# A change to a kernel

A Trainium2 kernel in raw Bass. Each change is traced through the code before it is run; then its result is given, and at the end why.

## The inputs

From the reference program:

~~~python
D_MODEL = 1024
BATCH = 1
SEQ = 256
DEPTH = 1
N_HEADS_A = 8
HEAD_DIM = 64
WIDTH_A = N_HEADS_A * HEAD_DIM
IDX_HEADS = 8
IDX_DIM = 64
TOPK_MAX = 256
N_HEADS_B = 8
WIDTH_B = N_HEADS_B * HEAD_DIM
N_BUCKETS = 32
MAX_DISTANCE = 128
PEER_HEADS = 8
N_KEYS = 128
N_EXPERTS = N_KEYS * N_KEYS
PEER_QDIM = 256
PEER_HALF = PEER_QDIM // 2
PEER_TOPK = 16
Q_BLOCK = 128
TOK_CHUNK = 128
EPS = 1e-6
IN_SPLIT_SIZES = (WIDTH_A, WIDTH_A, WIDTH_A,
                  IDX_HEADS * IDX_DIM, IDX_DIM, IDX_HEADS,
                  WIDTH_B, WIDTH_B, WIDTH_B,
                  D_MODEL, D_MODEL)
IN_WIDTH = 3 * WIDTH_A + IDX_HEADS * IDX_DIM + IDX_DIM + IDX_HEADS + 3 * WIDTH_B + 2 * D_MODEL
MEM_LEN = 256
CONV_CH = D_MODEL // 4
MOBA_WIDTH = D_MODEL // 2
N_MOBA_HEADS = MOBA_WIDTH // HEAD_DIM
GLA_WIDTH = D_MODEL // 4
N_GLA_HEADS = 4
GLA_DV = GLA_WIDTH // N_GLA_HEADS
GLA_DK = GLA_DV // 2
GLA_KEY_WIDTH = N_GLA_HEADS * GLA_DK
GLA_GATE_RANK = 16
GLA_CHUNK = 64
def setup_inputs(seed=0):
    out = dict(first_inputs(seed))
    for name, value in second_inputs(seed + 1).items():
        if name != "x":
            out[name + "_2"] = value
    return out
def setup_inputs(seed=0):
    import zlib
    import numpy as np
    out = dict(_drawn_inputs(seed))
    spreads = {}
    factors = {'b_ada': 3.869,
     'norm1_g': 3.13,
     'norm2_g': 2.907,
     'sc_conv_b_2': 6.102,
     'gla_b_gate_2': 8.0,
     'gla_norm_g_2': 4.015,
     'norm_xattn_g_2': 8.0,
     'norm_mem_g_2': 7.302,
     'ffn_conv_b_2': 23.552,
     'norm_ffn_g_2': 8.0}
    for name, (base, spread) in spreads.items():
        noise = np.random.default_rng([zlib.crc32(name.encode()), seed]).standard_normal(out[name].shape)
        drawn = base * np.exp(spread * noise) if base else spread * noise
        out[name] = __import__('jax').numpy.asarray(drawn.astype(out[name].dtype))
    for name, factor in factors.items():
        out[name] = (out[name] * factor).astype(out[name].dtype)
    return out
~~~

## The kernel

This version passes the check below. Parts that the changes do not touch are left out, as marked.

~~~python
import math
from contextlib import ExitStack
import numpy as np
import concourse.bass as bass
from concourse import mybir
from concourse.alu_op_type import AluOpType as ALU
ACT = mybir.ActivationFunctionType
F32 = mybir.dt.float32
U32 = mybir.dt.uint32
F32R = mybir.dt.float32r
AX = mybir.AxisListType.X
T = 256
# ... lines 13 to 19 left out
class Port:
# ... lines 21 to 23 left out
    def wait_ge(self, sem, v):
        if self.met.get(id(sem), 0) < v:
            self.e.wait_ge(sem, v)
            self.met[id(sem)] = v
class Tally:
    def __init__(self, sem):
        self.sem = sem
        self.n = 0
    def up(self, ins):
        ins.then_inc(self.sem, 1)
        self.n += 1
        return self.n
# ... lines 36 to 38 left out
    def start(self, steps):
        self.left.append(steps)
# ... lines 41 to 49 left out
def tri3(ap, n):
    return ap.rearrange("p (a b) -> p a b", a=n)
class Plan:
    def __init__(self):
        self.units = []
        self.part = {}
        self.at = {}
    def add(self, name, n, where, kind="split"):
# ... lines 58 to 64 left out
        turn, last, uses = {}, {}, {}
        self.slot, self.use, self.slot_prev = [0] * n, [0] * n, [None] * n
# ... lines 67 to 72 left out
    def buffers(self, ring_of, lead_of, late):
# ... lines 74 to 76 left out
        last, at, hi, raw = {}, {}, 0, 0
        order, newest, before = {}, None, ()
# ... lines 79 to 152 left out
def stream_plan():
    P = Plan()
    P.add("w_ada", 16, "far", "raw")
    for nm, k in [("w_qi", 4), ("w_ki", 1), ("w_wi", 1), ("w_qb", 4), ("w_kb", 4), ("w_vb", 4)]:
        P.add(nm, k, "far")
    for nm, k in [("w_qa", 4), ("w_ka", 4), ("w_va", 4), ("w_g", 16), ("w_pb", 4)]:
        for _ in range(k):
            P.add(nm, 1, "far")
            P.add("w_ada", 1, "far", "raw")
    P.add("w_pa", 4, "far")
    P.add("w_o", 8, "far")
    P.add("w_pq", 16, "four")
# ... lines 165 to 172 stand in the diff
    ring4, ring3, ring7 = tuple(range(4)), tuple(range(3)), tuple(range(7))
    def ring_of(i):
        return ring7 if i >= UP0 else ring3 if i >= PA0 else ring4
    def lead_of(i):
        return 0 if i < QI0 - 1 else 3 if i < PA0 else 2 if i < UP0 else 6
    P.buffers(ring_of, lead_of, {QI0 + 2: QI0 + 1})
    first = [P.at[nm, j] for nm in ("w_pq", "w2_xq", "w_up") for j in range(2)]
    XV0, O0, DN6 = P.at["w2_xv", 0], P.at["w2_o", 0], P.at["w_dn", 6]
# ... lines 181 to 185 left out
        if XV0 <= i < XV0 + 4:
            return i != XV0 + 2
        return (PQ0 <= i < U0 + TB0 and i % 2 == 0) or (i >= U0 + TB0 and i % 3 == 0)
    P.lows(on_pool)
    P.products(
        [("lin", "w_qi", 4, 8), ("one", "w_ki"), ("one", "w_wi"), ("lin", "w_qb", 4, 8), ("lin", "w_kb", 4, 8), ("nat", "w_vb", 512),
         ("lin", "w_qa", 4, 8), ("lin", "w_ka", 4, 8), ("nat", "w_va", 512), ("lin", "w_g", 16, 8), ("lin", "w_pb", 8, 4),
# ... lines 193 to 206 stand in the diff
    out, n = {}, 0
    for name, blocks in [e[:2] for e in EVAC] + [("w_up", 22)]:
        ring = RINGS.get(name, (0, 1))
        for p in range(blocks):
            out[name, p] = ring[n % len(ring)]
            n += 1
    return out
def attention_banks():
    out, n = {}, 0
    for it in range(4):
        out[16 + it, "s"], out[16 + it, "t"] = 4 + it, it % 2
    for i0, items in ((0, 8), (8, 8)):
        for s in range(items + 2):
            for it, what in ((s, "s"), (s - 2, "t")):
                if 0 <= it < items:
# ... lines 222 to 228 stand in the diff
SUMS = (8, 3, 3, 1, 3, 8, 3)
def square_row(q, k):
    return ROW[k % 4] if q in (0, 3, 5) or k == 0 else (3, 4, 0)[(k - 1) % 3]
def adds_before(q):
    return sum(ADDS[:q])
def sums_before(q):
    return sum(SUMS[:q])
# ... lines 236 to 250 left out
def build(nc, A, out, scratch, x_kept):
    with ExitStack() as ctx:
        V, S, G, TE, SP = nc.vector, nc.scalar, nc.gpsimd, nc.tensor, nc.sync
        P = stream_plan()
# ... lines 255 to 257 left out
        def sb(name, shape, dt=F32, where=ctx):
            return where.enter_context(nc.sbuf_tensor(name, shape, dt))
        def sem(name):
# ... lines 261 to 264 left out
        H = sb("H", [128, 2, 8, T], F32R)
# ... lines 266 to 271 left out
        banks = [ctx.enter_context(nc.psum_tensor(f"bank{i}", [128, 512], F32)) for i in range(8)]
# ... lines 273 to 280 left out
        with ExitStack() as ph:
# ... lines 282 to 284 left out
            rt = sb("rt", [128, 3, 256], where=ph)
        far2 = sb("far2", [128, 6, UNIT])
        with ExitStack() as ph:
# ... lines 288 to 290 left out
            sc_g = sb("sc_g", [128, 1792], where=ph)
# ... lines 292 to 295 left out
        def pieces(t, *sizes):
            at, got = 0, []
# ... lines 298 to 334 left out
        xkT, xv, bmm, mqT, mkT, mv, ccT, uT, ctmp, gqk, goT, gv, lrT, sc_b, gt = pieces(
# ... lines 336 to 339 left out
        uv = tri3(uT, 2)
# ... lines 341 to 349 left out
        def vec(name, j, n=1):
            o = VO[name] + j
            return vecs[:, o:o + n]
        slot_in = [sem(f"slot_in{i}") for i in range(13)]
        vecs_in, cst_in, x_in, oh_in, rb_in, sk_in, mem_in, bmm_in, wg_in, bg_in, gc_in = (
            sem(n) for n in ("vecs_in", "cst_in", "x_in", "oh_in", "rb_in", "sk_in", "mem_in", "bmm_in", "wg_in", "bg_in", "gc_in"))
        skew_out, skew_in, y_out = sem("skew_out"), sem("skew_in"), sem("y_out")
        hi_done, lo_v, lo_g, pe_done, ev_a, ev_v = (sem(n) for n in ("hi_done", "lo_v", "lo_g", "pe_done", "ev_a", "ev_v"))
        cond_done, ada_done, ada_sum, mod_done, mod_prep = (sem(n) for n in ("cond_done", "ada_done", "ada_sum", "mod_done", "mod_prep"))
        sq_done, sq_add, sq_sum, rt_done, nw_done, r_done, n_t, n_hi, n_lo, n_keep = (
            sem(n) for n in ("sq_done", "sq_add", "sq_sum", "rt_done", "nw_done", "r_done", "n_t", "n_hi", "n_lo", "n_keep"))
        c_half, c_eps = sem("c_half"), sem("c_eps")
        gf_done, s2_sum, s2_cp, z_done, kp_done = (sem(n) for n in ("gf_done", "s2_sum", "s2_cp", "z_done", "kp_done"))
        b_rep, b_mm, b_cp = sem("b_rep"), sem("b_mm"), sem("b_cp")
        wi_t, wi_v, x_qk, x_rel, x_c, x_ws, x_af, x_md, x_ma, x_bm = (
            sem(n) for n in ("wi_t", "wi_v", "x_qk", "x_rel", "x_c", "x_ws", "x_af", "x_md", "x_ma", "x_bm"))
        k_qk, k_abs, k_e1, k_ln, k_min, k_lb, k_lm, k_m1, k_cum, k_suf, k_e2, k_m2, k_av, k_yh, k_yl = (
            sem(n) for n in ("k_qk", "k_abs", "k_e1", "k_ln", "k_min", "k_lb", "k_lm", "k_m1", "k_cum", "k_suf", "k_e2", "k_m2", "k_av", "k_yh", "k_yl"))
        a_qk, a_l, a_mx, a_ng, a_e, a_rc, a_sc, a_tr, a_pt, a_av, a_yh, a_yl = (
            sem(n) for n in ("a_qk", "a_l", "a_mx", "a_ng", "a_e", "a_rc", "a_sc", "a_tr", "a_pt", "a_av", "a_yh", "a_yl"))
        mg_sum, mg_hi, mg_lo, pk_mm, pk_s = (sem(n) for n in ("mg_sum", "mg_hi", "mg_lo", "pk_mm", "pk_s"))
# ... lines 371 to 374 left out
        g_p, g_a, g_v, g_g = sem("g_p"), sem("g_a"), sem("g_v"), sem("g_g")
        cv_z, cv_c, cv_hi, cv_lo = sem("cv_z"), sem("cv_c"), sem("cv_hi"), sem("cv_lo")
# ... lines 377 to 380 left out
        def evac(name, p):
            eng, n = EV[name, p]
            return (ev_a if eng == "A" else ev_v, n)
# ... lines 384 to 409 left out
        def tensor_program(t):
# ... lines 411 to 413 left out
            def mm(o, l, r, start, stop):
                return TE.matmul(o, l, r, start=start, stop=stop, skip_group_check=True)
# ... lines 416 to 440 left out
            def unit(name, conc=3):
                while U[st["pos"]][0] == "w_ada":
                    ada_unit()
                n = st["pos"]
                assert U[n][0] == name, (U[n], name)
                st["pos"] += 1
                jobs.step(conc)
                if P.lo_pool[n]:
                    t.wait_ge(lo_g, P.lo_no[n])
                else:
                    t.wait_ge(lo_v, P.lo_no[n])
                return buf(n)
            def lin(name, ncols, rhs, need, kt=8, conc=3, after_block=None, after_unit=None, both=False, order=range(8)):
                left = n = 0
                for p in range(ncols // 2):
                    b = None
                    if both and p == 0:
                        b = bank_of[name, p]
                        two = [unit(name, conc) for j in range(2)]
                        claim(b)
                        for k in order:
                            need(k)
                            for j, (wh, wl) in enumerate(two):
                                last = mm3(banks[b][:, j * T:(j + 1) * T], (wh[:, k * 128:(k + 1) * 128], wl[:, k * 128:(k + 1) * 128]), rhs(k),
                                           k == order[0] and j == 0, k == order[-1])
                                if k == order[-1]:
                                    last.then_inc(pe_done, 1)
                        freed[b] = evac(name, p) if name != "w_up" else (f_t2, 2)
                        if after_block:
                            after_block(p)
                        continue
                    for j in range(2):
                        for k in range(kt):
                            if left == 0:
                                wh, wl = unit(name, conc)
                                left = 8
                            if b is None:
                                b = bank_of[name, p]
                                claim(b)
                            o = (8 - left) * 128
                            left -= 1
                            need(k)
                            last = mm3(banks[b][:, j * T:(j + 1) * T], (wh[:, o:o + 128], wl[:, o:o + 128]), rhs(k), k == 0, k == kt - 1)
                            if left == 0 or (j == 1 and k == kt - 1):
                                last.then_inc(pe_done, 1)
                            if left == 0 and after_unit:
                                after_unit(n)
                                n += 1
                    freed[b] = (f_t2, 2 * p + 2) if name == "w_up" else evac("gated" if ("gated", p) in EV and name == "u" else name, p)
                    if after_block:
                        after_block(p)
# ... lines 492 to 520 left out
            hk, hkt = of(H), of_t(H)
# ... lines 522 to 612 left out
            mh = normed(0)
# ... lines 614 to 645 left out
            def stick_steps():
                yield
                yield
                for w in range(2):
# ... lines 650 to 673 left out
                    for p in range(2):
                        yb = 6 + p
                        claim(yb)
                        for i in (2 * p, 2 * p + 1):
# ... lines 678 to 683 left out
                            mm(o[:, 128:256], vb3[:, 1, 64 * h:64 * h + 64], z1[:, 256:384], False, True).then_inc(k_av, 1)
# ... lines 685 to 690 left out
            def need_a():
                t.wait_ge(*evac("w_qa", 1))
                t.wait_ge(*evac("w_ka", 1))
                t.wait_ge(*evac("w_va", 1))
# ... lines 695 to 700 left out
            lin("w_pb", 8, of(Yb), lambda k: t.wait_ge(k_yl, k + 1), kt=4)
# ... lines 702 to 704 left out
            lin("w_pa", 8, of(Ya), lambda k: t.wait_ge(a_yl, k + 1), kt=4)
            ada_total()
            lin("w_o", 8, hk, lambda k: t.wait_ge(mg_lo, k // 2 + 1))
            total(1)
            def key_scores(c):
                yield
                o = claim(c % 2)
                t.wait_ge(*evac("w_pq", c))
# ... lines 713 to 749 left out
            for i in range(128):
# ... lines 751 to 754 left out
                hi, lo = cf[i % 8]
# ... lines 756 to 807 left out
            for k in range(8):
                t.wait_ge(sq_done, 8 * 3 + k + 1)
                mm(banks[3][:, 0:T], gf2[:, k, :], rT[:, square_row(3, k), :], k == 0, k == 7).then_inc(s2_sum, 1)
# ... lines 811 to 818 left out
            mh = normed(3)
            lin("w2_mq", 4, hk, mh, both=True)
            lin("w2_mk", 4, hk, mh)
            lin_nat("w2_mv", hkt, mh, 512)
            def need_m():
                t.wait_ge(bmm_in, 16)
# ... lines 825 to 831 stand in the diff
                AT = sc_g[:, 0:1024].rearrange("p (h t c) -> p h t c", h=4, t=2)
                St = sc_g[:, 1024:1792].rearrange("p (c e) -> p c e", c=3)
                o = claim(6)
                t.wait_ge(*evac("w2_lr", 0))
                t.wait_ge(wg_in, 16)
                t.wait_ge(bg_in, 16)
                for tt in range(2):
                    o_ = o[:, tt * 128:(tt + 1) * 128]
                    mm(o_, lrT[0:16, tt * 128:(tt + 1) * 128], gt[0:16, 1280:1408], True, False)
# ... lines 841 to 846 stand in the diff
                for tt in range(2):
                    last = mm(o[:, tt * 128:(tt + 1) * 128], la[:, tt * 128:(tt + 1) * 128], tri64, True, True)
# ... lines 849 to 864 stand in the diff
                yield
                t.wait_ge(g_a, GA["ke"])
# ... lines 867 to 876 stand in the diff
                    b = 6 + pr
                    for tt in range(2):
                        for j in range(2):
                            h = 2 * pr + j
                            t.wait_ge(g_g, 2 * h + 2)
                            mm(banks[b][64 * j:64 * j + 64, tt * 128:(tt + 1) * 128], gv[:, tt * 256 + 64 * h:tt * 256 + 64 * h + 64],
                               AT[:, h, tt, :], tt == 0, False)
                    for c in range(1, 4):
                        last = mm(banks[b][:, c * 64:(c + 1) * 64], St[:, c - 1, pr * 128:(pr + 1) * 128], eb[:, c * 64:(c + 1) * 64], False, True)
                    last.then_inc(g_p, 1)
                yield
                t.wait_ge(g_a, GA["sq"])
                mm(banks[6][:, :], bd64, gt[:, 0:512], True, True).then_inc(g_p, 1)
# ... lines 890 to 900 stand in the diff
                    t.wait_ge(cv_lo, 1)
                elif k < 6:
                    t.wait_ge(a_yl, 4 + k - 1)
                else:
                    t.wait_ge(g_v, GV["lo"])
            lin("w2_o", 8, of(Ym), mixed, both=True, order=(2, 3, 4, 5, 0, 1, 6, 7))
# ... lines 907 to 910 left out
            lin("w2_xq", 2, hk, normed(4), both=True)
            def need_x():
                t.wait_ge(*evac("w2_xq", 0))
                t.wait_ge(*evac("w2_xk", 0))
                t.wait_ge(*evac("w2_xv", 0))
# ... lines 916 to 923 left out
            lin("w2_xo", 8, of(Ym), lambda k: t.wait_ge(a_yl, 8 + k + 1), kt=2, after_block=sum_behind)
# ... lines 925 to 927 left out
            lin("w_dn", 8, of(act_t), lambda k: t.wait_ge(f_lo, k + 1), kt=22)
            total(6)
            assert st["pos"] == len(U)
        def scalar_program(s):
            jobs = Jobs()
            st = {"pos": 0}
            def splits():
                for m in P.hi_at[st["pos"]]:
# ... lines 936 to 938 left out
                    if m >= UP0 and P.buf[m] >= 3:
                        s.wait_ge(ev_v, EV["w2_xo", 3][1])
                    S.copy(buf(m)[0], slots[P.slot[m]]).then_inc(hi_done, 1)
                st["pos"] += 1
            def unit(name, conc=3):
                while U[st["pos"]][0] == "w_ada":
                    splits()
                assert U[st["pos"]][0] == name, (U[st["pos"]], name)
                splits()
                jobs.step(conc)
            def units(name, n, conc=3):
                for _ in range(n):
                    unit(name, conc)
            def take_out(name, p):
                s.wait_ge(pe_done, P.block_no[name, p])
                return banks[bank_of[name, p]][:, :]
            def copy_out(name, p, dst, width=512, rows=128):
                S.copy(dst, take_out(name, p)[0:rows, 0:width]).then_inc(ev_a, 1)
            def lin_copy(name, ncols, dst):
                for p in range(ncols // 2):
                    units(name, 2)
                    copy_out(name, p, dst[:, p * 512:(p + 1) * 512])
# ... lines 961 to 1004 left out
            def norm_steps(i, shift=None):
                for j in range(8):
                    tmp, hi = rT[:, ROW[j % 4], :] if i else xs3[:, j, :], hi_of(i)[:, j, :]
                    s.wait_ge(n_t, 8 * i + j + 1)
                    if shift:
                        S.activation(hi, tmp, ACT.Identity, bias=shift(j)).then_inc(n_hi, 1)
                    else:
                        S.copy(hi, tmp).then_inc(n_hi, 1)
# ... lines 1013 to 1016 left out
            def attend(att, first_need):
# ... lines 1018 to 1032 left out
                def turned(it):
# ... lines 1034 to 1041 left out
                    S.copy(PT[:, :, 0:W], tri3(banks[att_bank[i0 + it, "t"]][:, :], 2)[:, :, 0:W]).then_inc(a_pt, 1)
# ... lines 1043 to 1105 left out
            def stick_steps():
# ... lines 1107 to 1109 left out
                for w in range(2):
# ... lines 1111 to 1130 left out
                    for p in range(2):
                        s.wait_ge(k_av, 4 * w + 2 * p + 2)
                        S.copy(Yb[:, 0, 2 * w + p, :], banks[6 + p][:, 0:256]).then_inc(k_yh, 1)
# ... lines 1134 to 1144 left out
            for c in range(8):
                units("w_g", 2)
                S.activation(sg[:, c * 512:(c + 1) * 512], take_out("w_g", c), ACT.Sigmoid).then_inc(ev_a, 1)
# ... lines 1148 to 1151 left out
            for c in range(4):
                unit("w_pa")
                s.wait_ge(mg_sum, c + 1)
                S.copy(flat(H[:, 0, 2 * c:2 * c + 2, :]), sg[:, c * 512:(c + 1) * 512]).then_inc(mg_hi, 1)
# ... lines 1156 to 1165 left out
            def key_scores(c):
                yield
                s.wait_ge(pk_mm, c + 1)
                S.copy(SC[:, :, 2 * c:2 * c + 2, :], banks[c % 2][:, :].rearrange("p (t j n) -> p t j n", t=2, j=2)).then_inc(pk_s, 1)
# ... lines 1170 to 1190 left out
            def take_u(c):
# ... lines 1192 to 1199 left out
                ins.then_inc(ev_a, 1)
# ... lines 1201 to 1209 left out
            def coef(i):
                s.wait_ge(t_out, 64)
                if ("gated", i // 2) in EV:
                    s.wait_ge(*evac("gated", i // 2))
                if i >= 8:
                    s.wait_ge(pe_done, P.unit_no[P.at["v", i - 8]])
                S.copy(cf[i % 8][0], P3[:, i, :]).then_inc(c_hi, 1)
# ... lines 1217 to 1236 left out
            for i in (1, 3):
                S.copy(fn[:, i * 512:(i + 1) * 512], banks[i][:, :]).then_inc(fn_a, 1)
# ... lines 1239 to 1242 left out
            unit("w2_xv")
# ... lines 1244 to 1249 left out
            unit("w2_xv")
            norm(3)
            s.wait_ge(r_done, 4)
            S.activation(rT[:, 1, :], banks[7][:, 0:T], ACT.Abs_reciprocal_sqrt, bias=eps).then_inc(rt_done, 1)
            copy_out("w2_xv", 0, xv)
            lin_copy("w2_mq", 4, mqT)
            lin_copy("w2_mk", 4, mkT)
            nat_copy("w2_mv", mv, 512)
# ... lines 1258 to 1268 stand in the diff
                s.wait_ge(g_p, 1)
                S.activation(la, banks[6][:, 0:256], ACT.Abs).then_inc(g_a, 1)
                s.wait_ge(g_a, 1)
                S.activation(la, la, ACT.Exp, scale=-1.0).then_inc(g_a, 1)
# ... lines 1273 to 1278 stand in the diff
                S.activation(eb, bT, ACT.Exp).then_inc(g_a, 1)
                S.activation(en, bT, ACT.Exp, scale=-1.0).then_inc(g_a, 1)
                for c in range(4):
                    S.activation(kend[:, c * 64:(c + 1) * 64], bT[:, c * 64:(c + 1) * 64], ACT.Exp, scale=-1.0,
                                 bias=bT[:, c * 64 + 63:c * 64 + 64]).then_inc(g_a, 1)
# ... lines 1284 to 1300 stand in the diff
                s.wait_ge(g_p, 13)
                S.activation(gt[:, 0:512], banks[6][:, :], ACT.Abs_reciprocal_sqrt, bias=eps).then_inc(g_a, 1)
                yield
                yield
# ... lines 1305 to 1318 stand in the diff
                units("w2_o", 2)
                add(c)
            jobs.finish()
            unit("w2_xk")
            root(4)
            scaled = norm_steps(4)
            for _ in range(2):
                next(scaled)
            unit("w2_xk")
            for _ in scaled:
                pass
            copy_out("w2_xk", 0, xkT)
            lin_copy("w2_xq", 2, xqT)
# ... lines 1332 to 1334 left out
            for c in range(4):
                if c % 2 == 0:
                    unit("w2_xo")
                for i in (2 * c, 2 * c + 1):
                    s.wait_ge(ev_v, EV["w2_xo", c][1] - 1 + i % 2)
# ... lines 1340 to 1342 left out
            def ffn_steps(c):
# ... lines 1344 to 1346 left out
                S.activation(e, ftmp[:, c % 4, 0:256], ACT.Silu).then_inc(f_e, 1)
# ... lines 1348 to 1350 left out
                S.copy(act_t[:, 0, c, :], e).then_inc(f_hi, 1)
            for c in range(22):
# ... lines 1353 to 1356 left out
                for j in range(2):
                    i = 2 * c + j
                    S.activation(ftmp[:, c % 4, j * 256:(j + 1) * 256], o[:, j * T:(j + 1) * T], ACT.Identity, bias=vec("f_b", i),
                                 scale=vec("f_w", 88 + i)).then_inc(f_id, 1)
# ... lines 1361 to 1369 left out
        def vector_program(v):
            jobs = Jobs()
            st = {"pos": 0, "low": 0, "ada": 0, "sum": 0}
            def lows_until(n):
                while st["low"] < n:
                    for m in P.lo_at[st["low"]]:
                        if not P.lo_pool[m]:
                            hi, lo = buf(m)
                            v.wait_ge(hi_done, P.hi_no[m])
                            V.tensor_tensor(lo, slots[P.slot[m]], hi.bitcast(F32), ALU.subtract).then_inc(lo_v, 1)
# ... lines 1380 to 1383 left out
            def lows_ahead():
                lows_until(st["pos"] + 1)
            def mod_part(g):
# ... lines 1387 to 1390 left out
                V.tensor_tensor(mod[:, c:c + 8], o[:, 0:8], vec("b_ada", c, 8), ALU.add).then_inc(mod_done, 1)
# ... lines 1392 to 1413 left out
            def unit(name, conc=3):
                while U[st["pos"]][0] == "w_ada":
                    ada_unit()
                assert U[st["pos"]][0] == name, (U[st["pos"]], name)
                lows()
                jobs.step(conc)
            def units(name, n, conc=3):
                for _ in range(n):
                    unit(name, conc)
            def take_out(name, p):
                v.wait_ge(pe_done, P.block_no[name, p])
                return banks[bank_of[name, p]][:, :]
            nw = Tally(nw_done)
            def newton(y, ms, out, last, e=EPS):
                nw.up(V.scalar_tensor_tensor(out=out, in0=ms, scalar=e, in1=y, op0=ALU.add, op1=ALU.mult))
                v.wait_ge(nw.sem, nw.n)
                nw.up(V.tensor_tensor(out, out, y, ALU.mult))
                v.wait_ge(nw.sem, nw.n)
# ... lines 1432 to 1554 left out
            def index_steps():
                for tt in range(2):
# ... lines 1557 to 1565 left out
                    for h in range(1, 8):
                        v.wait_ge(xc.sem, xc.n)
                        ins = V.scalar_tensor_tensor(out=acc, in0=rel[:, h, :], scalar=sm[:, 48 + 8 * tt + h:49 + 8 * tt + h], in1=acc,
# ... lines 1569 to 1784 left out
            def gate(g):
# ... lines 1786 to 1789 left out
                v.wait_ge(*evac("u", n // 2 - 1))
                V.tensor_tensor(d[:, 0:n, :], o[:, 0:n, :], d[:, 0:n, :], ALU.mult)
                V.tensor_copy(d[:, n:128, :], o[:, n:128, :]).then_inc(t_out, 1)
            def take_gated(c):
                n = gated_before(c)
                o, d = tri3(banks[bank_of["u", c]][:, :], 2)[:, :, 0:n], P3[:, 2 * c:2 * c + 2, 0:n]
                v.wait_ge(*evac("u", c))
                v.wait_ge(t_out, n // 4)
                V.tensor_tensor(d, o, d, ALU.mult).then_inc(ev_v, 1)
            for n in range(128):
                unit("u")
                if n == TB0 - 2:
                    jobs.finish()
                    v.wait_ge(rt_m, 2)
                    V.tensor_scalar(cpn, rt[:, 1, :], -1.0, None, ALU.mult).then_inc(t_neg, 1)
# ... lines 1805 to 1811 left out
            def coef(i):
                hi, lo = cf[i % 8]
                v.wait_ge(c_hi, i + 1)
                V.tensor_tensor(lo, P3[:, i, :], hi.bitcast(F32), ALU.subtract).then_inc(c_lo, 1)
# ... lines 1816 to 1825 left out
            v.wait_ge(pe_done, P.unit_no[P.at["v", 127]])
# ... lines 1827 to 1838 left out
            def keep_steps():
# ... lines 1840 to 1844 left out
                keep(range(4), lambda j: vec("final_g", j))
                yield
                keep(range(4, 8), lambda j: vec("final_g", j))
            jobs.start(keep_steps())
            units("w2_mq", 4)
            units("w2_mk", 4)
# ... lines 1851 to 1857 stand in the diff
                gq, gk = gqk[:, 0:256], gqk[:, 256:512]
                oF, sqg = gt[:, 2048:2560], gt[:, 0:512]
                St = sc_g[:, 1024:1792].rearrange("p (c e) -> p c e", c=3)
                dec = sm[:, 120:124]
                hm2 = gt[:, 1664:1668].rearrange("p (h o) -> p h o", o=1).broadcast_to((128, 4, 64))
                v.wait_ge(g_p, 1)
                v.wait_ge(g_a, 1)
                V.tensor_scalar(bT, banks[6][:, 0:256], 0.0, None, ALU.min).then_inc(g_v, 1)
                v.wait_ge(g_v, 1)
                v.wait_ge(g_a, 3)
                V.tensor_tensor(la, bT, la, ALU.subtract).then_inc(g_v, 1)
                v.wait_ge(g_v, 2)
# ... lines 1870 to 1875 stand in the diff
                V.tensor_tensor(en, gk, en, ALU.mult).then_inc(g_v, 1)
# ... lines 1877 to 1888 stand in the diff
                                               op0=ALU.mult, op1=ALU.add).then_inc(g_v, 1)
                yield
                yield
# ... lines 1892 to 1899 stand in the diff
                v.wait_ge(g_v, GV["ms"])
                V.scalar_tensor_tensor(out=rr, in0=t_, scalar=3.0, in1=sqg, op0=ALU.subtract, op1=ALU.mult).then_inc(g_v, 1)
                v.wait_ge(g_v, 14)
                yield
                V.scalar_tensor_tensor(out=oF, in0=oF, scalar=vec("gla_norm_g", 0), in1=rr, op0=ALU.mult, op1=ALU.mult).then_inc(g_v, 1)
                v.wait_ge(g_v, 15)
# ... lines 1906 to 1938 stand in the diff
                units("w2_o", 2)
                residual("w2_o", c, take_out("w2_o", c))
            jobs.finish()
            unit("w2_xk")
            lows_ahead()
            root(4)
            scaled = norm_steps(4, xT, lambda j: vec("norm_xattn_g", j))
            for _ in range(4):
                next(scaled)
            unit("w2_xk")
            lows_ahead()
            for _ in scaled:
                pass
            units("w2_xq", 2)
            jobs.start(attend(ATT_X, lambda: None))
            jobs.finish()
            for c in range(4):
                if c % 2 == 0:
                    unit("w2_xo")
# ... lines 1958 to 1995 left out
        def gpsimd_program(g):
            jobs = Jobs()
            st = {"pos": 0}
            def units(n):
                for _ in range(n):
                    for m in P.lo_at[st["pos"]]:
                        if P.lo_pool[m]:
                            hi, lo = buf(m)
                            g.wait_ge(hi_done, P.hi_no[m])
                            G.tensor_tensor(lo, slots[P.slot[m]], hi.bitcast(F32), ALU.subtract).then_inc(lo_g, 1)
                    st["pos"] += 1
                    jobs.step()
# ... lines 2008 to 2020 left out
            def norm_steps(i):
                for j in range(8):
                    tmp = rT[:, ROW[j % 4], :]
                    both = MH if i == 2 else H
                    hi, lo = both[:, 0, j, :].bitcast(F32), both[:, 1, j, :]
                    g.wait_ge(n_hi, 8 * i + j + 1)
                    G.tensor_tensor(lo, tmp, hi, ALU.subtract).then_inc(n_lo, 1)
# ... lines 2028 to 2085 left out
            units(3 + 1)
            G.memset(uv[:, :, 0:2], 0.0).then_inc(cv_z, 1)
            adds(3)
            units(2)
            norm(3)
            units(sum(P.part[n] for n in ("w2_mq", "w2_mk", "w2_mv", "w2_lr", "w2_gk")) - 1)
            AT = sc_g[:, 0:1024].rearrange("p (h t c) -> p h t c", h=4, t=2)
# ... lines 2093 to 2107 stand in the diff
            all_units("w2_xk")
            norm(4)
            all_units("w2_xq")
            all_units("w2_xo")
            norm(5)
            units(len(U) - st["pos"])
            adds(6)
# ... lines 2115 to 2165 left out
    same = (p[:, None] // 64 == p[None, :] // 64) & (p[:, None] <= p[None, :])
# ... lines 2167 to 2189 left out
def lay_out(i):
    f = {k: np.asarray(v) for k, v in i.items()}
    A = {}
    w = f["w_in"][0]
    o = np.cumsum([0, 512, 512, 512, 512, 64, 8, 512, 512, 512, 1024, 1024])
    part = [w[:, o[n]:o[n + 1]] for n in range(11)]
# ... lines 2196 to 2213 left out
    A["w2_cb"], A["w2_cc"], A["w2_ch"] = (tiles(p2[n], 8, 2) for n in range(3))
    A["w2_mq"], A["w2_mk"], A["w2_mv"] = tiles(p2[3], 8, 2), tiles(p2[4], 8, 2), rows(p2[5], 512)
    A["w2_gk"] = tiles(np.concatenate([p2[6], p2[7]], 1), 8, 2)
    A["w2_gv"], A["w2_go"] = rows(p2[8], 256), tiles(p2[9], 8, 2)
    A["w2_lr"] = tiles(pad(p2[10], 128), 8, 1)
    A["w2_o"] = tiles(f["w_out_2"][0], 8, 2)
    A["w2_xq"] = tiles(f["xattn_wq_2"][0], 8, 2)
    kv = f["xattn_wkv_2"][0]
    A["w2_xk"], A["w2_xv"] = tiles(kv[:, 0:256], 8, 2), rows(kv[:, 256:512], 256)
    A["w2_xo"] = tiles(f["xattn_wo_2"][0], 2, 8)
# ... lines 2224 to 2226 left out
    A["w_up"] = tiles(ag(f["ffn_w_up_2"][0]), 8, 2)
# ... lines 2228 to 2254 left out
    A, feeds = {}, {}
    for name, a in arrays.items():
        A[name] = nc.dram_tensor(f"in_{name}", a.shape, mybir.dt.from_np(a.dtype), kind="ExternalInput").ap()
# ... lines 2258 to 2266 left out
~~~

## The check

Each version is built for the chip and then run in the instruction-level simulator with its race detector on. The run must end, and the outputs must be finite and agree with the reference within bounds. A version can fail by a data race, a semaphore race, a deadlock, NaN or inf, wrong values, a read of memory that it has not written, or a refusal by the build. The simulator fills memory that was never written with NaN and refuses most reads of bytes that still belong to an earlier tile.

## Change 1, to the kernel above

~~~diff
--- before.py
+++ after.py
@@ -165,8 +165,8 @@
     P.add("u", 128, "four")
     P.add("v", 128, "four")
     P.add("w2_xv", 2, "four")
-    for nm, k in [("w2_mq", 4), ("w2_mk", 4), ("w2_mv", 4), ("w2_lr", 1), ("w2_gk", 2), ("w2_gv", 2), ("w2_go", 2),
-                  ("w2_cc", 2), ("w2_ch", 2), ("w2_cb", 2), ("w2_o", 8), ("w2_xk", 2), ("w2_xq", 2), ("w2_xo", 2), ("w_up", 44), ("w_dn", 22)]:
+    for nm, k in [("w2_mq", 4), ("w2_mk", 4), ("w2_mv", 4), ("w2_lr", 1), ("w2_gk", 2), ("w2_gv", 2),
+                  ("w2_cc", 2), ("w2_ch", 2), ("w2_cb", 2), ("w2_go", 2), ("w2_o", 8), ("w2_xk", 2), ("w2_xq", 2), ("w2_xo", 2), ("w_up", 44), ("w_dn", 22)]:
         P.add(nm, k, "far2")
     P.slots({"far": range(7), "four": range(4), "far2": list(range(7, 13)) + list(range(4))})
     PQ0, U0, PA0, UP0, QI0 = P.at["w_pq", 0], P.at["u", 0], P.at["w_pa", 0], P.at["w_up", 0], P.at["w_qi", 0]
@@ -193,14 +193,14 @@
          ("lin", "w_pa", 8, 4), ("lin", "w_o", 8, 8), ("lin", "w_pq", 16, 8), ("lin", "u", 128, 8)]
         + [("one", "v")] * 128 + [("nat", "w2_xv", 256)]
         + [("lin", "w2_mq", 4, 8), ("lin", "w2_mk", 4, 8), ("nat", "w2_mv", 512), ("one", "w2_lr"), ("lin", "w2_gk", 2, 8),
-           ("nat", "w2_gv", 256), ("lin", "w2_go", 2, 8), ("lin", "w2_cc", 2, 8), ("lin", "w2_ch", 2, 8), ("lin", "w2_cb", 2, 8),
+           ("nat", "w2_gv", 256), ("lin", "w2_cc", 2, 8), ("lin", "w2_ch", 2, 8), ("lin", "w2_cb", 2, 8), ("lin", "w2_go", 2, 8),
            ("lin", "w2_o", 8, 8), ("lin", "w2_xk", 2, 8), ("lin", "w2_xq", 2, 8), ("lin", "w2_xo", 8, 2), ("lin", "w_up", 44, 8), ("lin", "w_dn", 8, 22)])
     return P
 EVAC = [("w_qi", 2, "A", 1), ("w_ki", 1, "A", 1), ("w_wi", 1, "A", 1), ("w_qb", 2, "A", 1), ("w_kb", 2, "A", 1), ("w_vb", 2, "A", 1),
         ("w_qa", 2, "A", 1), ("w_ka", 2, "A", 1), ("w_va", 2, "A", 1), ("w_g", 8, "A", 1), ("w_pb", 4, "V", 1), ("w_pa", 4, "V", 1),
         ("w_o", 4, "V", 2), ("w_pq", 8, "A", 1), ("u", 64, "A", 1), ("w2_xv", 1, "A", 1), ("fn", 4, "V", 2),
         ("w2_mq", 2, "A", 1), ("w2_mk", 2, "A", 1), ("w2_mv", 2, "A", 1), ("w2_lr", 1, "A", 1), ("w2_gk", 1, "A", 1), ("w2_gv", 2, "A", 1),
-        ("w2_go", 1, "A", 1), ("w2_cc", 1, "A", 1), ("w2_ch", 1, "V", 1), ("w2_cb", 1, "V", 1), ("w2_o", 4, "V", 2), ("w2_xk", 1, "A", 1), ("w2_xq", 1, "A", 1),
+        ("w2_cc", 1, "A", 1), ("w2_ch", 1, "V", 1), ("w2_cb", 1, "V", 1), ("w2_go", 1, "A", 1), ("w2_o", 4, "V", 2), ("w2_xk", 1, "A", 1), ("w2_xq", 1, "A", 1),
         ("w2_xo", 4, "V", 2), ("w_dn", 4, "V", 2)]
 RINGS = {"w_pq": (4, 5, 6), "u": (4, 5, 6, 7), "w2_xk": (4, 5), "w2_xv": (6,), "fn": (4, 5, 0, 1), "w_up": (0, 1, 2, 3), "w_dn": (4, 5)}
 def block_banks():
@@ -222,7 +222,7 @@
                     out[i0 + it, what] = 4 + n % 2
                     n += 1
     return out
-GA = dict(bT=4, dec=11, at=11, ke=16, o=16, sq=19)
+GA = dict(bT=4, dec=11, at=11, ke=14, o=14, sq=17, rt=18, hi=19)
 GV = dict(min=1, la=3, qk=6, S=7, ms=13, lo=17)
 ROW = (2, 3, 4, 0)
 ADDS = (0, 5, 5, 7, 5, 0, 5)
@@ -825,7 +825,6 @@
                 t.wait_ge(*evac("w2_mv", 1))
             jobs.start(attend(ATT_M, need_m))
             one("w2_lr", hk, mh)
-            lin("w2_gk", 2, hk, mh)
             def gla_steps():
                 eb, en, kend, keN = gt[:, 512:768], gt[:, 768:1024], gt[:, 1024:1280], gt[:, 1792:2048]
                 tri64, la = gt[:, 1536:1664], gt[:, 0:256]
@@ -841,6 +840,7 @@
                     last = mm(o_, ones[0:1, :], gt[0:1, 1408:1536], False, True)
                 last.then_inc(g_p, 1)
                 yield
+                yield
                 o = claim(7)
                 t.wait_ge(gc_in, 16)
                 t.wait_ge(g_v, GV["la"])
@@ -849,16 +849,18 @@
                 last.then_inc(g_p, 1)
                 yield
                 yield
+                yield
                 t.wait_ge(g_v, GV["qk"])
                 for h in range(4):
                     if h >= 2:
-                        t.wait_ge(g_a, GA["at"] + h - 1)
-                    b = 6 + h % 2
+                        t.wait_ge(g_p, h + 1)
                     for tt in range(2):
-                        last = mm(banks[b][:, tt * 128:(tt + 1) * 128], en[32 * h:32 * h + 32, tt * 128:(tt + 1) * 128],
+                        c = 256 * (h // 2) + tt * 128
+                        last = mm(banks[6 + h % 2][:, c:c + 128], en[32 * h:32 * h + 32, tt * 128:(tt + 1) * 128],
                                   eb[32 * h:32 * h + 32, tt * 128:(tt + 1) * 128], True, True)
                     last.then_inc(g_p, 1)
-                t.wait_ge(g_a, GA["at"] + 3)
+                yield
+                t.wait_ge(g_a, GA["at"] + 1)
                 for tt in range(2):
                     last = TE.transpose(banks[6][:, tt * 128:(tt + 1) * 128], kend[:, tt * 128:(tt + 1) * 128], ident)
                 last.then_inc(g_p, 1)
@@ -867,10 +869,10 @@
                 t.wait_ge(*evac("w2_gv", 1))
                 for c in range(3):
                     r = slice(64 * (c % 2), 64 * (c % 2) + 64)
-                    if c == 2:
-                        t.wait_ge(g_v, GV["S"])
-                    mm(banks[7 - c % 2][:, 0:256], keN[r, (c // 2) * 128:(c // 2) * 128 + 128], gv[r, (c // 2) * 256:(c // 2) * 256 + 256],
+                    o = banks[6][:, 0:256] if c == 1 else banks[7][:, 128 * c:128 * c + 256]
+                    mm(o, keN[r, (c // 2) * 128:(c // 2) * 128 + 128], gv[r, (c // 2) * 256:(c // 2) * 256 + 256],
                        True, True).then_inc(g_p, 1)
+                yield
                 yield
                 for pr in range(2):
                     t.wait_ge(g_v, GV["S"] + 4)
@@ -890,11 +892,12 @@
                 freed[6] = (g_v, GV["ms"])
                 freed[7] = (g_a, GA["o"] + 2)
             jobs.start(gla_steps())
+            lin("w2_gk", 2, hk, mh)
             lin_nat("w2_gv", hkt, mh, 256)
-            lin("w2_go", 2, hk, mh)
             lin("w2_cc", 2, hk, mh)
             lin("w2_ch", 2, hk, mh)
             lin("w2_cb", 2, hk, mh)
+            lin("w2_go", 2, hk, mh)
             jobs.finish()
             def mixed(k):
                 if k < 2:
@@ -1258,11 +1261,9 @@
             jobs.start(attend(ATT_M, lambda: None))
             unit("w2_lr")
             copy_out("w2_lr", 0, lrT[0:16, :], T, 16)
-            lin_copy("w2_gk", 2, gqk)
             def gla_steps():
                 la, bT = gt[:, 0:256], gt[:, 256:512]
                 eb, en, kend, keN = gt[:, 512:768], gt[:, 768:1024], gt[:, 1024:1280], gt[:, 1792:2048]
-                AT = sc_g[:, 0:1024].rearrange("p (h t c) -> p h t c", h=4, t=2)
                 oF = gt[:, 2048:2560]
                 oT = tri3(oF, 2)
                 dec = sm[:, 120:124]
@@ -1273,6 +1274,7 @@
                 s.wait_ge(g_a, 2)
                 S.activation(la, la, ACT.Ln, bias=1.0).then_inc(g_a, 1)
                 yield
+                yield
                 s.wait_ge(g_p, 2)
                 S.copy(bT, banks[7][:, 0:256]).then_inc(g_a, 1)
                 s.wait_ge(g_a, GA["bT"])
@@ -1284,17 +1286,19 @@
                 S.activation(dec, bT[:, 63:256:64], ACT.Exp).then_inc(g_a, 1)
                 yield
                 yield
-                for h in range(4):
-                    s.wait_ge(g_p, 3 + h)
-                    S.copy(AT[:, h, :, :], banks[6 + h % 2][:, 0:256].rearrange("p (t c) -> p t c", t=2)).then_inc(g_a, 1)
+                yield
+                for i in range(2):
+                    s.wait_ge(g_p, 5 + i)
+                    S.copy(tri3(sc_g[:, 0:1024], 4)[:, i:4:2, :], tri3(banks[6 + i][:, :], 2)).then_inc(g_a, 1)
+                yield
                 s.wait_ge(g_p, 7)
                 S.copy(keN, banks[6][:, 0:256]).then_inc(g_a, 1)
+                yield
                 yield
                 yield
                 for pr in range(2):
                     s.wait_ge(g_p, 11 + pr)
                     S.copy(oT[:, pr, :], banks[6 + pr][:, 0:256]).then_inc(g_a, 1)
-                yield
                 s.wait_ge(g_a, GA["o"] + 2)
                 S.activation(gt[:, 0:512], oF, ACT.Square, scale=0.125).then_inc(g_a, 1)
                 yield
@@ -1305,14 +1309,15 @@
                 s.wait_ge(g_v, GV["lo"] - 1)
                 S.copy(flat(Ym[:, 0, 6:8, :]), oF).then_inc(g_a, 1)
             jobs.start(gla_steps())
+            lin_copy("w2_gk", 2, gqk)
             nat_copy("w2_gv", gv, 256)
-            units("w2_go", 2)
-            S.activation(goT, take_out("w2_go", 0), ACT.Silu).then_inc(ev_a, 1)
             lin_copy("w2_cc", 2, ccT)
             units("w2_ch", 2)
             units("w2_cb", 2)
             s.wait_ge(*evac("w2_cb", 0))
             S.copy(flat(Ym[:, 0, 0:2, :]), ctmp).then_inc(cv_hi, 1)
+            units("w2_go", 2)
+            S.activation(goT, take_out("w2_go", 0), ACT.Silu).then_inc(ev_a, 1)
             jobs.finish()
             add = squares(4, "w2_o")
             for c in range(4):
@@ -1851,7 +1856,6 @@
             units("w2_mv", 4)
             jobs.start(attend(ATT_M, lambda: v.wait_ge(bmm_in, 16)))
             unit("w2_lr")
-            units("w2_gk", 2)
             def gla_steps():
                 la, bT = gt[:, 0:256], gt[:, 256:512]
                 eb, en, kend = gt[:, 512:768], gt[:, 768:1024], gt[:, 1024:1280]
@@ -1870,6 +1874,7 @@
                 V.tensor_scalar(la, la, 1.0 / 16.0, None, ALU.mult).then_inc(g_v, 1)
                 yield
                 yield
+                yield
                 v.wait_ge(g_a, GA["dec"])
                 v.wait_ge(*evac("w2_gk", 0))
                 V.scalar_tensor_tensor(out=eb, in0=gq, scalar=32 ** -0.5, in1=eb, op0=ALU.mult, op1=ALU.mult).then_inc(g_v, 1)
@@ -1877,12 +1882,15 @@
                 V.tensor_tensor(kend, gk, kend, ALU.mult).then_inc(g_v, 1)
                 yield
                 yield
+                yield
+                yield
                 for c in range(3):
-                    v.wait_ge(g_p, 8 + c)
+                    v.wait_ge(g_p, 10)
                     if c == 0:
                         v.wait_ge(gc_in, 16)
-                    V.tensor_tensor(St[:, c, :].rearrange("p (h e) -> p h e", h=4),
-                                    banks[7 - c % 2][:, 0:256].rearrange("p (h e) -> p h e", h=4), hm2, ALU.mult).then_inc(g_v, 1)
+                    o = banks[6][:, 0:256] if c == 1 else banks[7][:, 128 * c:128 * c + 256]
+                    V.tensor_tensor(St[:, c, :].rearrange("p (h e) -> p h e", h=4), o.rearrange("p (h e) -> p h e", h=4),
+                                    hm2, ALU.mult).then_inc(g_v, 1)
                     if c:
                         v.wait_ge(g_v, GV["S"] + 2 * c - 1)
                         V.scalar_tensor_tensor(out=St[:, c, :], in0=St[:, c - 1, :], scalar=dec[:, c:c + 1], in1=St[:, c, :],
@@ -1892,8 +1900,7 @@
                 yield
                 v.wait_ge(g_p, 13)
                 t_, rr = sc_g[:, 1024:1536], sc_g[:, 0:512]
-                yield
-                v.wait_ge(g_a, 20)
+                v.wait_ge(g_a, GA["rt"])
                 V.tensor_tensor(t_, sqg, sqg, ALU.mult).then_inc(g_v, 1)
                 v.wait_ge(g_v, 12)
                 V.scalar_tensor_tensor(out=t_, in0=banks[6][:, :], scalar=EPS, in1=t_, op0=ALU.add, op1=ALU.mult).then_inc(g_v, 1)
@@ -1906,33 +1913,38 @@
                 v.wait_ge(*evac("w2_go", 0))
                 V.tensor_tensor(oF, oF, goT, ALU.mult).then_inc(g_v, 1)
                 yield
-                v.wait_ge(g_a, 21)
+                v.wait_ge(g_a, GA["hi"])
                 V.tensor_tensor(flat(Ym[:, 1, 6:8, :]), oF, flat(Ym[:, 0, 6:8, :]).bitcast(F32), ALU.subtract).then_inc(g_v, 1)
             jobs.start(gla_steps())
+            units("w2_gk", 2)
             units("w2_gv", 2)
-            units("w2_go", 2)
             units("w2_cc", 2)
             units("w2_ch", 2)
             o = take_out("w2_ch", 0)
             v.wait_ge(*evac("w2_cc", 0))
             V.tensor_tensor(uv[:, :, 2:258], tri3(o[:, :], 2), tri3(ccT, 2), ALU.mult).then_inc(ev_v, 1)
+            cc = Tally(cv_c)
+            def conv_steps():
+                v.wait_ge(*evac("w2_ch", 0))
+                v.wait_ge(cv_z, 1)
+                for j in range(2):
+                    c_ = ctmp[:, j * 256:(j + 1) * 256]
+                    cc.up(V.tensor_scalar(c_, uv[:, j, 2:258], vec("sc_w", 4 + j), vec("sc_b", j), ALU.mult, ALU.add))
+                    for tap in (1, 0):
+                        v.wait_ge(cc.sem, cc.n)
+                        cc.up(V.scalar_tensor_tensor(out=c_, in0=uv[:, j, tap:tap + 256], scalar=vec("sc_w", 2 * tap + j), in1=c_,
+                                                     op0=ALU.mult, op1=ALU.add))
+                    yield
+            jobs.start(conv_steps())
             units("w2_cb", 2)
-            cc = Tally(cv_c)
-            v.wait_ge(*evac("w2_ch", 0))
-            v.wait_ge(cv_z, 1)
-            for j in range(2):
-                c_ = ctmp[:, j * 256:(j + 1) * 256]
-                cc.up(V.tensor_scalar(c_, uv[:, j, 2:258], vec("sc_w", 4 + j), vec("sc_b", j), ALU.mult, ALU.add))
-                for tap in (1, 0):
-                    v.wait_ge(cc.sem, cc.n)
-                    cc.up(V.scalar_tensor_tensor(out=c_, in0=uv[:, j, tap:tap + 256], scalar=vec("sc_w", 2 * tap + j), in1=c_,
-                                                 op0=ALU.mult, op1=ALU.add))
-            lows_ahead()
             v.wait_ge(cc.sem, cc.n)
             o = take_out("w2_cb", 0)
             V.tensor_tensor(ctmp, o[:, :], ctmp, ALU.mult).then_inc(ev_v, 1)
+            unit("w2_go")
             v.wait_ge(cv_hi, 1)
             V.tensor_tensor(flat(Ym[:, 1, 0:2, :]), ctmp, flat(Ym[:, 0, 0:2, :]).bitcast(F32), ALU.subtract).then_inc(cv_lo, 1)
+            unit("w2_go")
+            lows_ahead()
             jobs.finish()
             v.wait_ge(n_keep, 8)
             for c in range(4):
@@ -2093,15 +2105,16 @@
             def gla_steps():
                 yield
                 yield
+                yield
                 for h in range(4):
-                    g.wait_ge(g_a, GA["at"] + h + 1)
+                    g.wait_ge(g_a, GA["at"] + h % 2 + 1)
                     G.affine_select(out=AT[:, h, :, :], in_=AT[:, h, :, :], compare_op=ALU.is_ge, fill=0.0, base=0,
                                     pattern=[[0, 2], [1, 128]], channel_multiplier=-1).then_inc(g_g, 1)
                     g.wait_ge(g_g, 2 * h + 1)
                     G.affine_select(out=AT[:, h, :, 64:128], in_=AT[:, h, :, 64:128], compare_op=ALU.is_ge, fill=0.0, base=-64,
                                     pattern=[[0, 2], [0, 64]], channel_multiplier=1).then_inc(g_g, 1)
             jobs.start(gla_steps())
-            units(sum(P.part[n] for n in ("w2_gv", "w2_go", "w2_cc", "w2_ch", "w2_cb")))
+            units(sum(P.part[n] for n in ("w2_gv", "w2_cc", "w2_ch", "w2_cb", "w2_go")))
             jobs.finish()
             adds(4)
             all_units("w2_o")
~~~

### Trace

1. The hunks in order.
- Stream plan, `products`, `EVAC`: `w2_go` moves behind `w2_cb`; the bank ring (0, 1) and `ev_a` numbers shift.
- `GA`: `ke` 14, `o` 14, `sq` 17, new `rt` 18 and `hi` 19, all on `g_a`.
- Tensor: `lin("w2_gk")` moves behind `jobs.start(gla_steps())`; yields are added.
- Tensor scores: four heads packed into banks 6 and 7, column `256 * (h // 2) + tt * 128`; the `g_a` wait becomes `t.wait_ge(g_p, h + 1)`; the transposes into bank 6 wait `g_a` at `GA["at"] + 1`.
- Tensor states: c = 2 goes to `banks[7][:, 256:512]`; the wait on `GV["S"]` is removed.
- Scalar: two AT copies in place of four; the Silu of `w2_go` moves after the `cv_hi` copy.
- Vector: states wait `g_p` 10; `GA["rt"]`, `GA["hi"]`; the convolution becomes the job `conv_steps`, started before `units("w2_cb", 2)`.
- GpSimd: one more yield; wait `GA["at"] + h % 2 + 1`.

2. Count of `g_a`. Abs 1, Exp 2, Ln 3, `bT` 4, `eb` 5, `en` 6, `kend` 7 to 10, `dec` 11, AT copies 12 and 13, `keN` 14, `oT` 15 and 16, Square 17, root 18, `Ym` copy 19. These agree with `ke=14`, `o + 2 = 16`, `sq=17`, `rt=18`, `hi=19`. Count of `g_p`: gate 1, cumulative sum 2, heads 3 to 6, transposes 7, states 8 to 10, outputs 11 and 12, `bd64` 13; unchanged by the diff.

3. Score matmuls. h = 0: bank 6, columns 0:256, `g_p` 3. h = 1: bank 7, 0:256, `g_p` 4. h = 2: bank 6, 256:512, `g_p` 5. h = 3: bank 7, 256:512, `g_p` 6. Heads 0 and 2 use row tiles at partitions 0 and 64 and share bank 6. The Trainium skill, page PSUM, states that different row tiles must not write one bank at the same time. Is that ordered? h = 2 waits `g_p` 3 and h = 3 waits `g_p` 4, the completions of h = 0 and h = 1, so it is. Each matmul has start and stop set; a start clears bits and leaves data, and nothing accumulates, so head 0 survives in bank 6.

4. AT copies. i = 0 waits `g_p` 5, reads all of bank 6 as two rows of 256, writes rows 0 and 2 of `tri3(sc_g[:, 0:1024], 4)`, which are heads 0 and 2. i = 1 waits `g_p` 6, reads bank 7, writes heads 1 and 3. During copy 0 TensorE may write, of banks 6 and 7, only bank 7. GpSimd waits 12 for h = 0, 2 and 13 for h = 1, 3, which matches the copy that wrote each head.

5. Transposes write `banks[6][:, 0:256]` after `g_a` 12, the copy out of bank 6. `keN` is copied at `g_p` 7 and gives `g_a` 14. The state matmuls wait 14, which also covers copy 13 out of bank 7 and the `keN` read of bank 6. c = 0: bank 7, 0:256, rows 0:64. c = 1: bank 6, 0:256, rows 64:128. c = 2: bank 7, 256:512, rows 0:64, the same row tile as c = 0. VectorE now waits `g_p` 10 before any of its three reads, so the removed wait on `GV["S"]` is not needed; its `o` expression names the same columns as the writer's.

6. Moved `w2_gk`. The reader of `gq` and `gk` keeps `v.wait_ge(*evac("w2_gk", 0))`, and the reader of `goT` keeps `v.wait_ge(*evac("w2_go", 0))`. On ScalarE the `ev_a` order is gk, gv, cc, go, the order of the new `EVAC`. Whether the new yield counts leave every engine able to reach these copies depends on `Jobs.step`, which is left out.

7. The convolution. Before the change the six instructions were issued inline, so `cc.n` was 6 at `v.wait_ge(cc.sem, cc.n)` ahead of `V.tensor_tensor(ctmp, o[:, :], ctmp, ALU.mult)`. Now `start` only does `self.left.append(steps)`, and the body is issued by `jobs.step(conc)` inside `unit`, with `conc=3`. Two units of `w2_cb` lie between the start and the wait. `conv_steps` needs two advances: j = 0 gives `cc.n` 3, j = 1 gives `cc.n` 6. The list holds at most `attend(ATT_M)`, `gla_steps` and `conv_steps`, three jobs. The body of `step` is left out. The yields elsewhere line up with one advance per job per unit. On that reading both halves are issued by the two units and the wait is for 6.

8. Reads in `conv_steps`. `uv[:, j, 2:258]` is written by VectorE with `then_inc(ev_v, 1)` and waited for by `evac("w2_ch", 0)`; the margin `uv[:, :, 0:2]` is covered by `v.wait_ge(cv_z, 1)`. Each tap waits on the tally of the one before it. The final product waits on the tally and on `pe_done` through `take_out`. These close.

9. `cv_hi` chain. VectorE increments `ev_v` for `w2_cb`, then runs `unit("w2_go")`, then waits `cv_hi` 1. ScalarE waits `evac("w2_cb", 0)` after its `w2_cb` units and then increments `cv_hi`. The removed `lows_ahead()` was followed only by VectorE's own waits and `take_out("w2_cb")`, whose lows come with its units. Inside the first `unit("w2_go")` VectorE runs lows and a step of its jobs before the `cv_hi` wait. ScalarE's `cv_hi` copy needs only the `ev_v` increment already issued, so ScalarE is not held by anything that VectorE issues later.

10. Step alignment of `gla_steps`, counting advances from the first `w2_gk` unit; twelve units follow (gk, gv, cc, ch, cb, go). Tensor: gate 1, sum 3, scores 6, transposes 7, states 8, outputs 10, `bd64` 11. Scalar: Abs 1, `bT` 3, AT 6, `keN` 7, `oT` and Square 10, root about 11. Vector: gate 1, products 4, states 8, root stage about 11, gating about 12, `lo` in `finish`. Each waiter's advance is at or after its producer's. VectorE's gating waits on `evac("w2_go", 0)` at advance 12 or later, after the lows of the second `w2_go` unit; ScalarE issues that Silu after its own advance 12, and its wait on `GV["lo"] - 1` stands behind two further yields, at advance 13, inside `finish`. Had that wait come at advance 12 the engines would lock; by this count root is 11, the yields spend 12, and the wait falls after the Silu. Some yields lie in lines left out.

11. Bank ring. Blocks use banks 0 and 1 through `claim` and `freed`; the reorder moves one single-block entry, and `w2_o` keeps its position in the count. No buffer grows.

12. Weighing. The counts on `g_a` and `g_p` agree with every changed constant, and each shared bank has a wait. The riskiest new access is the pair of row tiles in bank 6, closed by `t.wait_ge(g_p, h + 1)`. The remaining risk is a cycle around the late `w2_go` Silu, with little slack in step 10. The forecast is a pass.

Verdict before the run: it passes the check (chance of passing: 70 in 100).

### Result

The version passed the check. It also gave the right result on a Trainium2 chip.

## Why change 1 passed

A near version failed with a data race:

~~~text
PsumBankConflict: PSUM bank conflict (core 0): PE WRITE(bank6) and the earlier PE WRITE(bank6) both use PSUM bank 6, partitions 0-31, and nothing orders them: the earlier instruction is PE instruction #7391 and engine PE is only synchronized with PE instructions through #7353. PSUM collision: two Tensor Engine matmuls from different row tiles (stationary operands at SBUF partitions 0 and 32, tiling mode 32x128) write the same PSUM bank quadrant (partitions 0-127 and 0-127) without ordering. The PE array runs different row tiles of one tiling mode concurrently; on trn2 this is NRT error 1004 (PSUM_COLLISION) at 4 or more fp32 columns per matmul and silently wrong sums at 1-2 columns.
[cut]
~~~

From that version to this one (the hunks that bear on the fault; 6 others are left out):

~~~diff
--- before.py
+++ after.py
@@ -853,10 +853,11 @@
                 t.wait_ge(g_v, GV["qk"])
                 for h in range(4):
+                    if h >= 2:
+                        t.wait_ge(g_p, h + 1)
                     for tt in range(2):
-                        c = 256 * (h % 2) + tt * 128
-                        last = mm(banks[6 + h // 2][:, c:c + 128], en[32 * h:32 * h + 32, tt * 128:(tt + 1) * 128],
+                        c = 256 * (h // 2) + tt * 128
+                        last = mm(banks[6 + h % 2][:, c:c + 128], en[32 * h:32 * h + 32, tt * 128:(tt + 1) * 128],
                                   eb[32 * h:32 * h + 32, tt * 128:(tt + 1) * 128], True, True)
-                    if h % 2:
-                        last.then_inc(g_p, 1)
+                    last.then_inc(g_p, 1)
                 yield
                 t.wait_ge(g_a, GA["at"] + 1)
~~~

The weak place is the score loop of `gla_steps`. Head h takes its stationary operand from `en[32 * h:32 * h + 32, ...]`, so each head is a different row tile, and four heads share two banks. The rule is in the Trainium skill, page "PSUM — Partial Sum Buffer", and the message repeats it: row tiles of one tiling mode run concurrently, so two of them writing one bank quadrant need to be ordered.

The near version used `banks[6 + h // 2]`. Heads 0 and 1 wrote bank 6 back to back with no wait. The message names bank 6 and operands at partitions 0 and 32, which fits that pair; disjoint columns did not help.

This version uses `banks[6 + h % 2]`, so neighbouring heads go to different banks. Bank 6 holds heads 0 and 2, bank 7 heads 1 and 3. Every head increments `g_p`, giving 3, 4, 5, 6, and `t.wait_ge(g_p, h + 1)` makes head 2 wait for 3 and head 3 for 4: the completion of the earlier writer of the same bank.

The code before the change also shared these banks, protected by `t.wait_ge(g_a, GA["at"] + h - 1)`; the new wait replaces it. No run of this layout without the wait is shown.

The trace in hindsight. Step 3 decided it: the row-tile rule, closed by `t.wait_ge(g_p, h + 1)` at 3 and 4, the pair type that the near version left unordered. These two remarks in the trace are false, and neither changes the verdict. Step 10 says that some yields lie in lines left out, but every yield of the four `gla_steps` is printed in the kernel or the diff. Step 9 calls `lows_ahead()` removed and followed only by VectorE's own waits and `take_out`; the diff moves it behind the second `unit("w2_go")`, and in its old place the wait on ScalarE's `cv_hi` and `jobs.finish()` followed it as well. The counts hold on recount: `g_a` to 19, `g_p` to 13.

Steps 7 and 10 rested on the left-out `Jobs.step`; step 9 did not count what the job step inside `unit("w2_go")` waits for; step 11 rested on the left-out `claim`. The pass settles the doubts of steps 6, 7, 10 and 12: the convolution was ordered before its product, and no cycle formed around the late Silu.

To carry over. When a change packs matmuls whose stationary operands start at different 32-partition row tiles into fewer PSUM banks, list bank and row tile for each trip. Check that every pair of different row tiles of one tiling mode on one bank quadrant has a wait that covers the earlier matmul's completion, or an explicit drain, between them, even where the columns are disjoint.
